# A change to a kernel

A Trainium2 kernel in raw Bass. Each change is traced through the code before it is run; then its result is given, and at the end why.

## The inputs

From the reference program:

~~~python
D_MODEL = 1024
BATCH = 1
SEQ = 256
DEPTH = 2
HEAD_DIM = 64
NSA_HEADS = 4
DIFF_HEADS = 4
FOX_HEADS = 8
NSA_WIDTH = NSA_HEADS * HEAD_DIM
DIFF_WIDTH = DIFF_HEADS * HEAD_DIM
FOX_WIDTH = FOX_HEADS * HEAD_DIM
MIX_WIDTH = NSA_WIDTH + DIFF_WIDTH + FOX_WIDTH
NSA_KV_HEADS = 1
NSA_GROUP = NSA_HEADS // NSA_KV_HEADS
NSA_BRANCHES = 3
CMP_BLOCK = 32
CMP_STRIDE = 16
CMP_HIDDEN = 256
SLC_BLOCK = 64
SLC_TOPK = 16
WINDOW = 512
DIFF_QK_DIM = HEAD_DIM // 2
DIFF_V_DIM = HEAD_DIM
D_FF = 2752
PLE_DIM = 256
ROPE_THETA = 10000.0
QUERY_BLOCK = 128
SLC_QUERY_BLOCK = 32
LN_EPS = 1e-5
NEG_BIG = -1e30
DEEPNORM_ALPHA = (2.0 * DEPTH) ** 0.25
DEEPNORM_BETA = (8.0 * DEPTH) ** -0.25
IN_SPLITS = (
    NSA_WIDTH,
    6 * NSA_KV_HEADS * HEAD_DIM,
    NSA_BRANCHES * NSA_HEADS,
    2 * DIFF_HEADS * DIFF_QK_DIM,
    2 * DIFF_HEADS * DIFF_QK_DIM,
    DIFF_HEADS * DIFF_V_DIM,
    FOX_WIDTH, FOX_WIDTH, FOX_WIDTH,
    FOX_HEADS,
)
IN_COLS = sum(IN_SPLITS)
N_MOD = 9
def setup_inputs(seed=0):
    out = dict(first_inputs(seed))
    for name, value in second_inputs(seed + 1).items():
        if name != "x":
            out[name + "_2"] = value
    return out
def setup_inputs(seed=0):
    import zlib
    import numpy as np
    out = dict(_drawn_inputs(seed))
    spreads = {}
    factors = {'fox_b_f': 51.448,
     'nsa_pos_k': 200.0,
     'nsa_pos_v': 200.0,
     'nsa_phi_k1': 28.798,
     'nsa_phi_k2': 28.361,
     'diff_lambda': 5.678,
     'diff_subln_g': 176.418,
     'ple_b_gate': 22.853,
     'conv_pw1_b_2': 8.0,
     'conv_dw_b_2': 6.09,
     'conv_ln_g_2': 3.005,
     'conv_ln_b_2': 8.0,
     'conv_pw2_b_2': 5.129,
     'attn_sink_2': 8.0,
     'nsa_phi_v1': 3.256,
     'nsa_phi_v2': 2.95}
    for name, (base, spread) in spreads.items():
        noise = np.random.default_rng([zlib.crc32(name.encode()), seed]).standard_normal(out[name].shape)
        drawn = base * np.exp(spread * noise) if base else spread * noise
        out[name] = __import__('jax').numpy.asarray(drawn.astype(out[name].dtype))
    for name, factor in factors.items():
        out[name] = (out[name] * factor).astype(out[name].dtype)
    return out
~~~

## The kernel

This version passes the check below. Parts that the changes do not touch are left out, as marked.

~~~python
import math
from contextlib import ExitStack
import numpy as np
import concourse.bass as bass
from concourse import mybir
P = 128
D = 1024
KT = D // P
S = 256
ST = S // P
DEPTH = 2
FF = 2816
FT = FF // P
Q = 512
RING = 11
# ... lines 16 to 22 left out
NC = (S - CMP_BLOCK) // CMP_STRIDE + 1
HID = 256
TAPS = 31
# ... lines 26 to 32 left out
AX = mybir.AxisListType
(T_CMP, T_KSLC, T_KWIN, T_FORGET, T_NQ, T_DQ, T_DK, T_FQ, T_FK) = (0, 1, 2, 3, 4, 6, 8, 10, 14)
PROJ_SCALE = [1.0, 1.0, 64 ** -0.5, 32 ** -0.5, 1.0, 64 ** -0.5, 64 ** -0.5, 1.0, 1.0]
V_SLC, V_WIN, V_DIFF, V_FOX, V_ALL = 0, 64, 128, 384, 896
def columns():
# ... lines 38 to 44 stand in the diff
                   (f"fox_b{l}", 1), (f"lam{l}", 4 * 32), (f"subln{l}", 64),
                   (f"ada_b{l}", NMOD * KT), (f"norm_g{l}", 3 * KT)]
    at, place = 0, {}
# ... lines 48 to 51 left out
def lay_constants(inp):
    place, width = columns()
    c = np.zeros((P, width), np.float32)
    def put(name, a, rows=slice(0, P)):
        s, w = place[name]
        c[rows, s:s + w] = a
# ... lines 58 to 80 left out
    ang = where * inv[p % 16][:, None]
    put("ax_cos", np.cos(ang))
    put("ax_sin", np.sin(ang) * np.where(p % 32 < 16, -1.0, 1.0)[:, None])
# ... lines 84 to 89 stand in the diff
    put("csil", np.stack([cols(inp["c_2"]), cols(inp["c_ctx_2"])], -1).reshape(P, KT * 2))
    put("final_g", cols(inp["final_g_2"]))
    put("sink", np.broadcast_to(inp["attn_sink_2"].reshape(1, 16), (P, 16)))
# ... lines 93 to 112 left out
def stream():
# ... lines 114 to 119 left out
    for l in range(DEPTH):
        yield from ffn(("ffn1", l))
        yield fills.pop()
# ... lines 123 to 130 stand in the diff
        yield from tiles(("w_out", l), KT)
        yield fills.pop()
        yield fills.pop()
# ... lines 134 to 215 left out
    at = 0
# ... lines 217 to 221 left out
    for kind, key, t, n, _ in items:
# ... lines 223 to 252 left out
        self.at = {}
    def __call__(self, sem, n=1):
        self.at[sem.name] = self.at.get(sem.name, 0) + n
        return self.at[sem.name]
    def now(self, sem):
        return self.at.get(sem.name, 0)
def build(nc, weights, consts, x_in, ctx_in, p_in, out, n_quarters):
# ... lines 260 to 262 left out
    with ExitStack() as stack:
        def sb(name, shape, dt=F32):
            return stack.enter_context(nc.sbuf_tensor(name, shape, dt))
        def sem(name):
            return stack.enter_context(nc.semaphore(name))
        ps = stack.enter_context(nc.psum_tensor("ps", [P, 8, 512], F32))
        raw = sb("raw", [P, RING, Q])
        high = sb("high", [P, RING, Q])
        low = sb("low", [P, RING, Q])
# ... lines 272 to 274 left out
        zh = sb("zh", [P, KT, 512])
        zl = sb("zl", [P, KT, 512])
# ... lines 277 to 288 left out
        kc = sb("kc", [P, NC])
        kc_t = sb("kc_t", [P, NC])
        vc_diag = sb("vc_diag", [P, 4 * 64])
# ... lines 292 to 297 stand in the diff
        subg = sb("subg", [P, 64])
        neg_max = sb("neg_max", [P, 32, 2])
        sums = sb("sums", [P, 32, 2])
        coef = sb("coef", [P, 32, 2])
# ... lines 302 to 310 left out
        proj = carve(0, 18, S)
        val = carve(4608, ST, V_ALL)
        probs = carve(6400, 3, 512)
        probs_t = carve(7936, 2, 512)
        heads = carve(8960, ST, D)
        forget = carve(11008, S)[0:8]
# ... lines 317 to 324 left out
        q_at = carve(0, KT, S)
        k_at = carve(2048, 2, 512)
        v_at = carve(3072, 4, 256)
        def c(name, rows=slice(0, P)):
            s, w = place[name]
            return cst[rows, s:s + w]
        def r(ap):
            return ap.bitcast(F32R)
# ... lines 333 to 357 left out
        proj_ready = sem("proj_ready")
        val_ready = sem("val_ready")
# ... lines 360 to 362 left out
        rope_ready = sem("rope_ready")
# ... lines 364 to 369 left out
        kc_swapped = sem("kc_swapped")
        kc_ready = sem("kc_ready")
# ... lines 372 to 377 stand in the diff
        cmp_in = sem("cmp_in")
        cmp_exp = sem("cmp_exp")
# ... lines 380 to 383 left out
        score_ready = sem("score_ready")
        max_ready = sem("max_ready")
        exp_done = sem("exp_done")
        sink_ready = sem("sink_ready")
        turned = sem("turned")
# ... lines 389 to 436 left out
            return ps[:, 4 + b, :].rearrange("p (t s) -> p t s", t=2)
        def halves(T):
# ... lines 439 to 444 stand in the diff
                for i in range(4):
                    maps = [(T_DQ + n, T_DK + n, 32 * i, 32, V_DIFF + 64 * (2 * n + i // 2), None) for n in range(2)]
                    jobs.append((t, maps, "diff0" if i % 2 == 0 else "diff1", 256 + 64 * (i // 2)))
                for kind, kt, vc in (("slc", T_KSLC, V_SLC), ("win", T_KWIN, V_WIN)):
                    for i in range(2):
                        maps = [(T_NQ + n, kt, 64 * i, 64, vc, None) for n in range(2)]
                        jobs.append((t, maps, kind, 64 * i))
                for m in range(2):
                    for i in range(2):
                        maps = [(T_FQ + 2 * m + n, T_FK + 2 * m + n, 64 * i, 64, V_FOX + 64 * (4 * m + 2 * n + i),
# ... lines 455 to 457 left out
        JOBS = mixer_jobs()
        JOBS2 = [(t, p, g, i) for t in range(ST) for p in range(2) for g in range(4) for i in range(2)]
        @block.sync
        def _(sp):
# ... lines 462 to 491 left out
        class PE:
# ... lines 493 to 511 left out
            def mm(self, out, lhsT, rhs, first, last, **kw):
                return nc.tensor.matmul(out, lhsT, rhs, start=first, stop=last, **kw)
            def mm3(self, out, lhsT, rhs, first, last, **kw):
                self.mm(out, r(lhsT[1]), r(rhs[0]), first, False, **kw)
                self.mm(out, r(lhsT[0]), r(rhs[1]), False, False, **kw)
                return self.mm(out, r(lhsT[0]), r(rhs[0]), False, last, **kw)
            def z(self, k, cols):
                return zh[:, k, cols], zl[:, k, cols]
            def quarter(self, lap=None):
                q, lo = self.q, self.split + 1
                assert not RAW[q]
                self.pe.wait_ge(low_ready, lo if lap is None else lap * (4 * STEPS) + lo)
                self.q += 1
                self.split += 1
                return high[:, q % RING, :], low[:, q % RING, :]
# ... lines 527 to 532 left out
            def done(self, mm):
                mm.then_inc(quarter_done, 1)
# ... lines 535 to 585 left out
                    m = nc.tensor.transpose(ps[:, bank, 2 * i:2 * i + 2], row_buf[:, i * P:i * P + P], c("ident", slice(0, 2))[:, 0:2])
# ... lines 587 to 624 left out
            def ple(self, l):
# ... lines 626 to 633 left out
                for k in range(2):
                    for a in range(2):
                        w = self.raw_quarter()
                        for i in range(4):
                            d = 4 * a + i
                            m = self.mm(y_tile(S, d), w[:, i * P:i * P + P], ple_p[:, l, k, :], k == 0 and d % 2 == 0, k == 1,
                                        skip_group_check=True)
# ... lines 641 to 645 left out
            def mixer(self, l):
# ... lines 647 to 649 left out
                for n in range(9):
                    if n >= 4:
                        pe.wait_ge(proj_ready, pr0 + n - 3)
                    for d in range(2):
# ... lines 654 to 661 left out
                        for t in range(ST):
                            for k in range(KT):
                                m = self.mm(ps[:, 7, 12 * t:12 * t + 12], x[:, k, t * P:t * P + P], wk[k][:, 32:44], k == 0, k == KT - 1)
                                if t == ST - 1 and k == KT - 2:
                                    self.done(m)
                        self.done(m)
# ... lines 668 to 673 stand in the diff
                for bank, (t, swap) in zip((4, 5, 6, 7), ((T_KSLC, "swap64"), (T_NQ, "swap64"), (T_DQ, "swap32"), (T_DK, "swap32"))):
                    self.mm(ps[:, bank, :], c(swap), proj[:, t:t + 2, :], True, True).then_inc(swapped, 1)
                pe.wait_ge(blocks_ready, seen(blocks_ready, 2))
                for n in range(CMP_BLOCK // 2):
                    w = self.raw_quarter()
                    for i in range(2):
                        m = self.mm(ps[0:2 * NC, 0, 0:HID], block_kv[:, 2 * n + i, :], w[:, i * HID:i * HID + HID],
# ... lines 681 to 694 stand in the diff
                m.then_inc(hid_turned, 1)
                two = [self.raw_quarter(), self.raw_quarter()]
# ... lines 697 to 701 left out
                pe.wait_ge(rope_ready, seen(rope_ready, 4))
# ... lines 703 to 707 left out
                self.mm(ps[:, 4, 0:NC], c("swap64"), kc[:], True, True).then_inc(kc_swapped, 1)
                pe.wait_ge(kc_ready, seen(kc_ready, 2))
                pe.wait_ge(val_ready, seen(val_ready, 1))
                for t in range(ST):
                    for h in (0, 2, 1, 3):
                        q = slice(64 * (h % 2), 64 * (h % 2) + 64)
                        at = (2 * t + h // 2) * 16
# ... lines 715 to 719 left out
                    m = nc.tensor.transpose(ps[:, 7, t * P:t * P + P], sc[:, t, :, :].rearrange("p a b -> p (a b)"), c("ident"))
                m.then_inc(cmp_turned, 1)
                self.fill(4, 3)
                pe.wait_ge(cmp_t, seen(cmp_t))
# ... lines 724 to 744 stand in the diff
                self.jobs(len(JOBS), 2, scores, blocks, lambda j, kb, v: val[:, kb, v:v + 64], lambda j: JOBS[j][0] + 1)
                self.turn_heads()
                self.square_product(S)
            def values(self, o, rows):
                for a in range(4):
                    h, lo = self.quarter()
                    for t in rows:
                        for i in range(2):
                            k = 2 * a + i
                            at = 256 * (t - rows[0])
                            m = self.mm3(o[:, at:at + 256], self.z(k, slice(t * P, t * P + P)), (h[:, i * 256:i * 256 + 256], lo[:, i * 256:i * 256 + 256]),
                                         k == 0 and at == 0, k == KT - 1, skip_group_check=True)
                    self.done(m)
# ... lines 758 to 778 stand in the diff
                        for i, (m, kb, at, v) in enumerate(blocks(a)):
                            o = self.mm(ps[:, 5 + a % 2, m * 64:m * 64 + 64], probs_t[:, a % 2, i * P:i * P + P], v_of(a, kb, v),
# ... lines 781 to 789 left out
                            o = nc.tensor.transpose(ps[:, 2 * t + b, i * P:i * P + P], heads[:, t, (4 * b + i) * P:(4 * b + i) * P + P], c("ident"))
# ... lines 791 to 814 left out
            def attention(self):
# ... lines 816 to 825 left out
                for a in range(4):
                    h, lo = self.quarter()
                    for t in range(4):
                        for i in range(2):
                            k = 2 * a + i
                            m = self.mm3(ps[:, 6 + t // 2, 256 * (t % 2):256 * (t % 2) + 256], self.z(k, slice(t * P, t * P + P)),
                                         (h[:, i * 256:i * 256 + 256], lo[:, i * 256:i * 256 + 256]), k == 0 and t % 2 == 0, k == KT - 1,
                                         skip_group_check=True)
                    self.done(m)
                pe.wait_ge(proj_ready, seen(proj_ready, 6))
                for n in range(4):
                    self.mm(ps[:, n, :], c("swapax"), q_at[:, 2 * n:2 * n + 2, :], True, True).then_inc(swapped, 1)
# ... lines 838 to 850 stand in the diff
                self.jobs(len(JOBS2), 1, scores, lambda j: [(0, kb, kb * P, None) for kb in range(4)], v_of, lambda j: 4)
                self.turn_heads()
# ... lines 853 to 856 left out
        def _(pe):
            stages(PE(pe))
        class Act:
# ... lines 860 to 866 left out
            def f(self, out, in_, func, **kw):
                return nc.scalar.activation(out, in_, func, **kw)
            def start(self):
                self.act.wait_ge(x_landed, 16)
            def high(self, lap=None):
# ... lines 872 to 876 left out
                at = 16 * (q // RING + 1)
                act.wait_ge(landed[q % RING], at if lap is None else lap * (16 * 4) + at)
                at = q - RING + 1 + RING
                act.wait_ge(quarter_done, at if lap is None else lap * (4 * STEPS) + at)
                self.f(r(high[:, q % RING, :]), raw[:, q % RING, :], ACT.Copy).then_inc(high_ready, 1)
# ... lines 882 to 884 left out
            def used(self, n):
                self.ahead(n)
                self.q += n
                self.act.wait_ge(quarter_done, self.q + RING)
            def split_x(self, T):
                if self.q:
                    self.ahead()
                for k in range(KT):
                    if self.q and k % 2 == 0:
                        self.act.wait_ge(res_ready, self.seen(res_ready))
                    self.f(r(zh[:, k, 0:T]), x[:, k, 0:T], ACT.Copy).then_inc(norm_ready, 1)
# ... lines 896 to 901 stand in the diff
                h0 = seen(hidden_ready, RING if seen.now(hidden_ready) == 0 else 0)
                self.ahead()
# ... lines 904 to 915 left out
                for f in range(FT):
# ... lines 917 to 919 left out
                    self.f(r(h_split[:, f % 2, 0, 0:T]), hidden[:, f, 0:T], ACT.Copy).then_inc(h_high, 1)
# ... lines 921 to 979 left out
            def ple(self, l):
                self.ahead(2)
                self.take_rows()
                for d in range(KT):
                    self.used(2)
                    self.f(square[:, d, 0:S], ps[:, d % 4, d // 4 * S:d // 4 * S + S], ACT.Sigmoid,
                           bias=c(f"ple_b{l}")[:, d:d + 1]).then_inc(sig_ready, 1)
# ... lines 987 to 991 left out
            def mixer(self, l):
# ... lines 993 to 995 left out
                for n in range(9):
                    self.used(4)
                    if n == 1:
                        self.f(proj[:, 2, :], ps[:, 1, 0:S], ACT.Copy)
                        self.f(proj[0:8, 3, :], ps[0:8, 1, S:512], ACT.Copy).then_inc(proj_ready, 1)
                        self.f(gates[:], ps[:, 7, 0:24], ACT.Sigmoid).then_inc(gates_ready, 1)
                    else:
                        self.f(proj[:, 2 * n:2 * n + 2, :], ps[:, n % 4, :], ACT.Copy, scale=PROJ_SCALE[n]).then_inc(proj_ready, 1)
# ... lines 1004 to 1007 left out
                self.f(fl[:, 1, :], fl[:, 0, :], ACT.Exp, scale=-1.0).then_inc(act_step, 1)
                act.wait_ge(act_step, seen(act_step))
                self.f(fl[:, 1, :], fl[:, 1, :], ACT.Ln, bias=c("eps", slice(0, 8))[:, 3:4]).then_inc(forget_act, 1)
# ... lines 1011 to 1021 stand in the diff
                self.f(sc[:].rearrange("p t h c -> p (t h) c")[:, :, 0:NC], sc[:].rearrange("p t h c -> p (t h) c")[:, :, 0:NC],
                       ACT.Exp).then_inc(cmp_exp, 1)
                self.fill(0, 1)
                act.wait_ge(cmp_turned, seen(cmp_turned))
                self.f(pc_t.rearrange("p t q -> p (t q)"), ps[:, 7, 0:S], ACT.Copy).then_inc(cmp_t, 1)
                self.take_rows()
                self.fill(4, 3)
                self.ahead()
                self.take_rows()
# ... lines 1031 to 1037 stand in the diff
                self.f(rms[:], rms[:], ACT.Sqrt, bias=c("eps")[:, 1:2], scale=1.0 / 64).then_inc(rms_act, 1)
                self.turn_heads()
                self.last_product()
# ... lines 1041 to 1046 left out
            def jobs(self, n, exps):
                act, seen = self.act, self.seen
                m0, t0 = seen.now(max_ready), seen.now(turned)
                for j in range(n):
                    act.wait_ge(max_ready, m0 + j + 1)
                    if j >= 3:
                        act.wait_ge(turned, t0 + j - 2)
# ... lines 1054 to 1064 left out
            def conv(self):
                act, seen = self.act, self.seen
                for n in range(KT):
# ... lines 1068 to 1072 left out
                    self.f(gated[:, n % 2, :], ps[:, 2 * (n % 2) + 1, :], ACT.Sigmoid,
                           bias=c("pw1_b")[:, KT + n:KT + n + 1]).then_inc(sig_ready, 1)
# ... lines 1075 to 1082 left out
                self.f(std[:], ps[:, 1, :], ACT.Sqrt, bias=c("eps")[:, 2:3]).then_inc(std_ready, 1)
                self.fill(6, 7)
                for k in range(KT):
                    act.wait_ge(scaled_ready, seen(scaled_ready))
                    self.f(conv_out[:, k, :], conv_out[:, k, :], ACT.Silu, bias=c("conv_ln_b")[:, k:k + 1]).then_inc(act_step, 1)
                    act.wait_ge(act_step, seen(act_step))
                    self.f(r(zh[:, k, :]), conv_out[:, k, :], ACT.Copy).then_inc(norm_ready, 1)
                self.take_rows()
                self.last_product()
            def attention(self):
                act, seen = self.act, self.seen
                for n in range(5):
                    self.used(4)
                    if n < 4:
                        self.f(q_at[:, 2 * n:2 * n + 2, :], ps[:, n, :], ACT.Copy, scale=64 ** -0.5).then_inc(proj_ready, 1)
                    else:
                        for d in range(2):
                            self.f(k_at[:, d, :], ps[:, 4 + d, :], ACT.Copy).then_inc(proj_ready, 1)
                self.used(4)
# ... lines 1102 to 1110 stand in the diff
                self.jobs(len(JOBS2), exps)
                self.turn_heads()
                self.last_product()
            def finish(self):
# ... lines 1115 to 1119 left out
                self.f(std[:, 0:S], ps[:, 0, 0:S], ACT.Sqrt, bias=c("eps")[:, 2:3]).then_inc(std_ready, 1)
        @block.scalar
        def _(act):
            stages(Act(act))
        class Dve:
# ... lines 1125 to 1128 left out
                self.n = 0
                self.fills = 0
                self.taken = 0
# ... lines 1132 to 1137 stand in the diff
                v.wait_ge(x_landed, 16)
            def link(self, ins):
                self.steps += 1
                ins.then_inc(dve_step, 1)
                self.dve.wait_ge(dve_step, self.steps)
            def low(self, lap=None):
# ... lines 1144 to 1148 left out
                self.dve.wait_ge(high_ready, self.n if lap is None else lap * (4 * STEPS) + self.n)
                self.tt(r(low[:, q % RING, :]), raw[:, q % RING, :], high[:, q % RING, :], ALU.subtract).then_inc(low_ready, 1)
# ... lines 1151 to 1153 left out
            def used(self, n):
                self.ahead(n)
                self.q += n
                self.dve.wait_ge(quarter_done, self.q + RING)
            def tt(self, out, a, b, op):
                return nc.vector.tensor_tensor(out, a, b, op)
# ... lines 1160 to 1291 left out
            def mixer(self, l):
# ... lines 1293 to 1297 left out
                nc.vector.tensor_reduce(lam_s[:, 0:2], lam_t[:].rearrange("p (a b) -> p a b", a=2), AX.X, ALU.add).then_inc(lam_in, 1)
                self.ts(subg[:], c(f"subln{l}"), 1.0 - lam_init, None, ALU.mult)
                v.wait_ge(proj_ready, seen(proj_ready, 2))
# ... lines 1301 to 1304 left out
                for half in range(2):
                    rows = slice(64 * half, 64 * half + 64)
# ... lines 1307 to 1309 left out
                    self.tt(block_kv[rows, :, NC * half:NC * half + NC], window, pos, ALU.add).then_inc(blocks_ready, 1)
                for n in range(7):
                    self.used(4)
# ... lines 1313 to 1318 stand in the diff
                self.rotate(proj[:, T_DQ:T_DQ + 2, :], 6, "diff")
                self.rotate(proj[:, T_DK:T_DK + 2, :], 7, "diff")
                v.wait_ge(forget_act, seen(forget_act))
                self.link(self.tt(fl[:, 3, :], fl[:, 1, :], fl[:, 2, :], ALU.subtract))
# ... lines 1323 to 1334 stand in the diff
                i.then_inc(kc_ready, 1)
                v.wait_ge(kc_swapped, seen(kc_swapped))
                self.link(self.tt(kc_t[:], ps[:, 4, 0:NC], c("kc_sin"), ALU.mult))
                self.link(self.tt(kc[:], kc[:], c("kc_cos"), ALU.mult))
                self.tt(kc[:], kc[:], kc_t[:], ALU.add).then_inc(kc_ready, 1)
                v.wait_ge(cmp_scores, seen(cmp_scores))
                add = c("cmp_add").rearrange("p (t c) -> p t c", t=ST).unsqueeze(2).broadcast_to([P, ST, 2, NC])
                for i in range(2):
                    src = ps[:, 5 + i, 0:64].rearrange("p (t s c) -> p t s c", t=ST, s=2)[:, :, :, 0:NC]
# ... lines 1344 to 1346 left out
                self.tt(s3, s3, cmp_m[:].unsqueeze(2).broadcast_to([P, 8, NC]), ALU.subtract).then_inc(cmp_in, 1)
# ... lines 1348 to 1358 left out
                self.ahead()
                v.wait_ge(cmp_out, seen(cmp_out))
# ... lines 1361 to 1370 stand in the diff
                    self.link(nc.vector.reciprocal(coef[:, j, :], sums[:, j, :]))
                    if kind in ("slc", "win"):
                        h = at // 64
                        self.link(self.tt(coef[:, j, :], coef[:, j, :], g[:, t, h:4:2, 1 if kind == "slc" else 2], ALU.mult))
                    if kind == "diff1":
                        self.link(self.ts(coef[:, j, :], coef[:, j, :], lam_s[:, 2:3], None, ALU.mult))
                    one = heads[:, t, at:at + 64]
                    dst = bass.AP(one.tensor, one.offset, [list(one.ap[0]), [P, 2], [1, 64]])
                    src = ps[:, 5 + b, 0:P].rearrange("p (m d) -> p m d", m=2)
                    cf = coef[:, j, :].unsqueeze(2).broadcast_to([P, 2, 64])
                    v.wait_ge(out_ready, seen(out_ready))
                    if kind in ("fox", "diff0"):
                        self.tt(dst, src, cf, ALU.mult).then_inc(out_taken, 1)
                    else:
                        half = tmp[:, 0, 0:P].rearrange("p (m d) -> p m d", m=2)
                        self.tt(half, src, cf, ALU.mult).then_inc(out_taken, 1)
                        v.wait_ge(out_taken, self.taken0 + j + 1)
                        self.link(self.tt(dst, dst, half, ALU.add))
                def copy(j, b):
                    n = 2 * (JOBS[j][0] + 1) * P
                    nc.vector.tensor_copy(probs_t[:, b, 0:n], ps[:, 3 + b, 0:n]).then_inc(probs_t_ready, 1)
# ... lines 1392 to 1397 left out
                nc.vector.tensor_reduce(rms[:].rearrange("p (t h) -> p t h", t=ST), sq, AX.X, ALU.add).then_inc(rms_in, 1)
# ... lines 1399 to 1406 left out
            def turn_heads(self):
                v, seen = self.dve, self.seen
                for t in range(ST):
                    for b in range(2):
                        v.wait_ge(heads_ready, seen(heads_ready))
                        rows = slice(t * P, t * P + P)
                        self.tt(r(zl[:, 4 * b:4 * b + 4, rows]), ps[:, 2 * t + b, :].rearrange("p (k q) -> p k q", k=4),
                                zh[:, 4 * b:4 * b + 4, rows], ALU.subtract).then_inc(in_ready, 1)
            def last_product(self):
                for n in range(4):
                    self.used(4)
            def jobs(self, n, maxima, copy, take):
# ... lines 1419 to 1433 stand in the diff
                v, seen = self.dve, self.seen
                for k, h, cols in pieces(T):
                    self.stt(x[:, k, cols], y_tile(T, k)[:, cols], mods[:, g, k, h:h + 1], x[:, k, cols], ALU.mult, ALU.add).then_inc(res_ready, 1)
                v.wait_ge(res_ready, seen(res_ready, KT * T // S))
            def conv(self):
# ... lines 1439 to 1444 left out
                for n in range(KT):
# ... lines 1446 to 1453 left out
                    for t in range(1, TAPS):
                        last = t == TAPS - 1
                        dst = conv_out[:, n, :].rearrange("p (a s) -> p a s", a=2) if last else acc
# ... lines 1457 to 1475 left out
                for k in range(KT):
                    v.wait_ge(norm_ready, seen(norm_ready))
                    self.tt(r(zl[:, k, :]), conv_out[:, k, :], zh[:, k, :], ALU.subtract).then_inc(in_ready, 1)
# ... lines 1479 to 1488 left out
            def attention(self):
# ... lines 1490 to 1492 left out
                v.wait_ge(proj_ready, seen(proj_ready, 6))
                self.ahead()
# ... lines 1495 to 1504 stand in the diff
                def take(j, b):
                    t, p, g, i = JOBS2[j]
                    h = 4 * (2 * p + i) + g
                    v.wait_ge(sink_ready, seen(sink_ready))
                    self.link(self.tt(sums[:, j, 0:1], sums[:, j, 0:1], sink_e[:, j:j + 1], ALU.add))
                    self.link(nc.vector.reciprocal(coef[:, j, 1:2], sums[:, j, 0:1]))
                    v.wait_ge(out_ready, seen(out_ready))
                    self.ts(heads[:, t, 64 * h:64 * h + 64], ps[:, 5 + b, 0:64], coef[:, j, 1:2], None, ALU.mult).then_inc(out_taken, 1)
                self.jobs(len(JOBS2), maxima, copy, take)
                self.ts(rms[:, 0:1], coef[:, 0, 0:1], 1.0, None, ALU.mult).then_inc(heads_whole, 1)
# ... lines 1515 to 1524 left out
        def _(dve):
            stages(Dve(dve))
        @block.gpsimd
        def _(pool):
# ... lines 1529 to 1554 left out
~~~

## The check

Each version is built for the chip and then run in the instruction-level simulator with its race detector on. The run must end, and the outputs must be finite and agree with the reference within bounds. A version can fail by a data race, a semaphore race, a deadlock, NaN or inf, wrong values, a read of memory that it has not written, or a refusal by the build. The simulator fills memory that was never written with NaN and refuses most reads of bytes that still belong to an earlier tile.

## Change 1, to the kernel above

~~~diff
--- before.py
+++ after.py
@@ -38,7 +38,7 @@
     widths = [("ident", P), ("swap64", P), ("swap32", P), ("swapax", P), ("mean", P), ("low", P), ("high", P),
               ("nsa_cos", S), ("nsa_sin", S), ("diff_cos", S), ("diff_sin", S), ("ax_cos", S), ("ax_sin", S),
               ("cmp_add", ST * NC), ("cmp_mul", ST * NC), ("kc_cos", NC), ("kc_sin", NC),
-              ("eps", 4), ("csil", KT * 2), ("final_g", KT), ("sink", 16), ("conv_w", KT * TAPS),
+              ("eps", 4), ("pick", 8), ("csil", KT * 2), ("final_g", KT), ("sink", 16), ("conv_w", KT * TAPS),
               ("conv_b", KT), ("conv_ln_g", KT), ("conv_ln_b", KT), ("pw1_b", 2 * KT), ("pw2_b", KT)]
     for l in range(DEPTH):
         widths += [(f"ln_g{l}", 3 * KT), (f"ln_b{l}", 3 * KT), (f"ple_b{l}", KT), (f"pos{l}", CMP_BLOCK),
@@ -84,6 +84,7 @@
     seen = (ends[None, None, :] <= np.arange(S).reshape(ST, P).T[:, :, None])
     put("cmp_add", np.where(seen, 0.0, NEG).reshape(P, ST * NC))
     put("cmp_mul", np.where(seen, 1.0, 0.0).reshape(P, ST * NC))
+    put("pick", (p[:, None] % 32 == np.arange(8)[None, :]).astype(np.float32))
     put("eps", np.array([4e-5, 1e-5, 1e-6, 1.0], np.float32))
     def cols(a):
         return a.reshape(-1, P).T
@@ -123,8 +124,8 @@
         yield fills.pop()
         yield from (("tile", ("w_in", l), t, 2, t == T_FORGET) for t in range(18))
         yield from (("values", ("w_v", l), t, 4, False) for t in range(3))
+        yield ("tile", ("w_v", l), 6, 2, False)
         yield ("phi", l, 0, 16, True)
-        yield ("tile", ("w_v", l), 6, 2, False)
         yield ("phi2", l, 0, 2, True)
         yield fills.pop()
         yield fills.pop()
@@ -292,6 +293,11 @@
         sc = sb("sc", [P, ST, 4, PITCH])
         cmp_m = sb("cmp_m", [P, 8])
         cmp_s = sb("cmp_s", [P, 8])
+        ident_r = sb("ident_r", [P, P])
+        low_r = sb("low_r", [P, P])
+        high_r = sb("high_r", [P, P])
+        pick_r = sb("pick_r", [64, 8])
+        forget_r = sb("forget_r", [64, S])
         gates = sb("gates", [P, ST, 12])
         lam_t = sb("lam_t", [P, 64])
         lam_s = sb("lam_s", [P, 4])
@@ -372,6 +378,13 @@
         forget_in = sem("forget_in")
         forget_act = sem("forget_act")
         forget_ready = sem("forget_ready")
+        forget_high = sem("forget_high")
+        forget_low = sem("forget_low")
+        cmp_taken = sem("cmp_taken")
+        qk_high = sem("qk_high")
+        qk_low = sem("qk_low")
+        masks_ready = sem("masks_ready")
+        forget_cleared = sem("forget_cleared")
         lam_in = sem("lam_in")
         lam_act = sem("lam_act")
         cmp_scores = sem("cmp_scores")
@@ -439,6 +452,17 @@
             return [slice(i, i + S) for i in range(0, T, S)]
         def pieces(T):
             return [(k, h, cols) for k in range(KT) for h, cols in enumerate(halves(T))]
+        ROPED = (T_KSLC, T_NQ, T_DQ, T_DK)
+        FOXES = (T_FQ, T_FQ + 2, T_FK, T_FK + 2)
+        def halves_at(z, t, n=1):
+            if t >= T_FQ:
+                return z[:, t - T_FQ:t - T_FQ + n, S:512]
+            at = 2 * ROPED.index(t if t in ROPED else t - 1) + (t not in ROPED)
+            return z[:, at:at + n, 0:S]
+        def score_bank(j):
+            return (0, 1, 2, 7)[j % 4]
+        def flat(z):
+            return z[:].rearrange("p a b -> p (a b)")
         def mixer_jobs():
             jobs = []
             for t in range(ST):
@@ -668,6 +692,15 @@
                 for n in range(3):
                     pe.wait_ge(proj_ready, pr0 + 9 + n - 3)
                     self.values(ps[:, (9 + n) % 4, :], range(ST))
+                pe.wait_ge(val_ready, seen.now(val_ready) + 2)
+                for a in range(2):
+                    h, lo = self.quarter()
+                    for t in range(ST):
+                        for i in range(4):
+                            k = 4 * a + i
+                            m = self.mm3(ps[:, 1 + t, 0:P], self.z(k, slice(t * P, t * P + P)), (h[:, i * P:i * P + P], lo[:, i * P:i * P + P]),
+                                         k == 0, k == KT - 1)
+                    self.done(m)
                 pe.wait_ge(proj_ready, seen(proj_ready, 9))
                 pe.wait_ge(gates_ready, seen(gates_ready))
                 self.fills_out()
@@ -681,14 +714,6 @@
                                     n == 0 and i == 0, n == CMP_BLOCK // 2 - 1 and i == 1)
                     self.done(m)
                 pe.wait_ge(val_ready, seen(val_ready, 3))
-                for a in range(2):
-                    h, lo = self.quarter()
-                    for t in range(ST):
-                        for i in range(4):
-                            k = 4 * a + i
-                            m = self.mm3(ps[:, 1 + t, 0:P], self.z(k, slice(t * P, t * P + P)), (h[:, i * P:i * P + P], lo[:, i * P:i * P + P]),
-                                         k == 0, k == KT - 1)
-                    self.done(m)
                 pe.wait_ge(gelu_ready, seen(gelu_ready))
                 for h in range(2):
                     m = nc.tensor.transpose(ps[:, 0, 2 * NC * h:2 * NC * h + 2 * NC], hid_r[:, h * P:h * P + P], c("ident", slice(0, 2 * NC))[:, 0:2 * NC])
@@ -724,21 +749,35 @@
                 for t in range(ST):
                     m = self.mm(ps[:, 7, t * 256:t * 256 + 256], pc_t[:, t, :], vc_diag[:], True, True)
                 m.then_inc(cmp_out, 1)
-                pe.wait_ge(forget_ready, seen(forget_ready))
+                pe.wait_ge(forget_low, seen(forget_low))
+                pe.wait_ge(qk_low, seen(qk_low, 8))
+                if l == 0:
+                    pe.wait_ge(masks_ready, 3)
                 self.fills_out()
-                def scores(j, bank):
-                    t, maps, _, _ = JOBS[j]
+                def scores(first):
+                    if first == 2:
+                        pe.wait_ge(cmp_taken, l + 1)
+                    pair = (first, first + 1)
+                    t = JOBS[first][0]
                     kw = (t + 1) * P
-                    for m, (qt, kt, p0, wd, _, fh) in enumerate(maps):
-                        rows = slice(p0, p0 + wd)
-                        at = m * S
-                        self.mm(ps[:, bank, at:at + kw], proj[rows, qt, t * P:t * P + P], proj[rows, kt, 0:kw],
-                                True, False, skip_group_check=True)
-                        if fh is not None:
-                            self.mm(ps[:, bank, at:at + kw], c("ident", slice(0, 8))[:, fh:fh + 1].broadcast_to([8, P]), forget[:, 0:kw],
-                                    False, False, skip_group_check=True)
-                        o = self.mm(ps[:, bank, at + t * P:at + kw], c("ident"), c("low"), False, True, skip_group_check=True)
-                    o.then_inc(score_ready, 1)
+                    own = slice(t * P, t * P + P)
+                    for m in range(2):
+                        for n, (a, b) in enumerate(((zh, zh), (zl, zh), (zh, zl))):
+                            for j in pair:
+                                qt, kt, p0, wd, _, _ = JOBS[j][1][m]
+                                rows = slice(p0, p0 + wd)
+                                self.mm(ps[:, score_bank(j), m * S:m * S + kw], r(halves_at(a, qt)[rows, 0, own]), r(halves_at(b, kt)[rows, 0, 0:kw]),
+                                        m == 0 and n == 0, False, skip_group_check=True)
+                    for j in pair:
+                        for m in range(2):
+                            fh = JOBS[j][1][m][5]
+                            if fh is not None:
+                                self.mm(ps[:, score_bank(j), m * S:m * S + kw], r(pick_r[:, fh:fh + 1].broadcast_to([64, P])), r(forget_r[:, 0:kw]),
+                                        False, False, skip_group_check=True)
+                    for j in pair:
+                        both = ps[:, score_bank(j), :].rearrange("p (m k) -> p m k", m=2)[:, :, t * P:kw]
+                        self.mm(both, r(ident_r[:]), r(low_r[:].unsqueeze(1).broadcast_to([P, 2, P])), False, True,
+                                skip_group_check=True).then_inc(score_ready, 1)
                 def blocks(j):
                     t, maps, _, _ = JOBS[j]
                     return [(m, kb, m * S + kb * P, v) for m, (_, _, _, _, v, _) in enumerate(maps) for kb in range(t + 1)]
@@ -758,21 +797,21 @@
             def jobs(self, n, maps, scores, blocks, v_of, kbs):
                 pe, seen = self.pe, self.seen
                 e0, p0, o0 = seen.now(exp_done), seen.now(probs_t_ready), seen.now(out_taken)
-                for j in range(n + 2):
-                    if j < n:
-                        if j >= 3:
+                for j in range(n + 3):
+                    if j < n and j % 2 == 0:
+                        if j >= 4:
                             pe.wait_ge(exp_done, e0 + maps * (j - 2))
-                        scores(j, j % 3)
-                    if 1 <= j <= n:
-                        a = j - 1
+                        scores(j)
+                    if 2 <= j <= n + 1:
+                        a = j - 2
                         pe.wait_ge(exp_done, e0 + maps * (a + 1))
                         if a >= 2:
                             pe.wait_ge(probs_t_ready, p0 + a - 1)
                         for i, (m, kb, at, v) in enumerate(blocks(a)):
                             o = nc.tensor.transpose(ps[:, 3 + a % 2, i * P:i * P + P], probs[:, a % 3, at:at + P], c("ident"))
                         o.then_inc(turned, 1)
-                    if j >= 2:
-                        a = j - 2
+                    if j >= 3:
+                        a = j - 3
                         pe.wait_ge(probs_t_ready, p0 + a + 1)
                         if a >= 2:
                             pe.wait_ge(out_taken, o0 + a - 1)
@@ -838,13 +877,20 @@
                 self.mm(ps[:, 4, :], c("swapax"), k_at[:, :, 0:S], True, True).then_inc(swapped, 1)
                 pe.wait_ge(val_ready, seen(val_ready, 1))
                 pe.wait_ge(rope_ready, seen(rope_ready, 5))
-                def scores(j, bank):
-                    t, p, g, i = JOBS2[j]
-                    rows = slice(64 * i, 64 * i + 64)
-                    self.mm(ps[:, bank, :], q_at[rows, 4 * p + g, t * P:t * P + P], k_at[rows, p, :], True, False, skip_group_check=True)
-                    o = self.mm(ps[:, bank, P:2 * P] if t == 0 else ps[:, bank, 0:P], c("ident"), c("low" if t == 0 else "high"),
-                                False, True, skip_group_check=True)
-                    o.then_inc(score_ready, 1)
+                pe.wait_ge(qk_low, seen(qk_low, 6))
+                def scores(first):
+                    pair = (first, first + 1)
+                    for n, (a, b) in enumerate(((zh, zh), (zl, zh), (zh, zl))):
+                        for j in pair:
+                            t, p, g, i = JOBS2[j]
+                            rows = slice(64 * i, 64 * i + 64)
+                            at = S * (4 * p + g) + t * P
+                            self.mm(ps[:, score_bank(j), :], r(flat(a)[rows, at:at + P]), r(flat(b)[rows, 2048 + 512 * p:2048 + 512 * p + 512]),
+                                    n == 0, False, skip_group_check=True)
+                    for j in pair:
+                        t = JOBS2[j][0]
+                        self.mm(ps[:, score_bank(j), P:2 * P] if t == 0 else ps[:, score_bank(j), 0:P], r(ident_r[:]), r((low_r if t == 0 else high_r)[:]),
+                                False, True, skip_group_check=True).then_inc(score_ready, 1)
                 def v_of(j, kb, v):
                     t, p, g, i = JOBS2[j]
                     return v_at[:, kb, 64 * (2 * p + i):64 * (2 * p + i) + 64]
@@ -896,6 +942,9 @@
                 if not self.q:
                     self.ahead()
                     self.act.wait_ge(consts_landed, 16)
+                    for dst, src in ((ident_r, "ident"), (low_r, "low"), (high_r, "high")):
+                        self.f(r(dst[:]), c(src), ACT.Copy).then_inc(masks_ready, 1)
+                    self.f(r(pick_r[:]), c("pick", slice(0, 64)), ACT.Copy)
                     self.f(cs[:].rearrange("p k c -> p (k c)"), c("csil"), ACT.Silu).then_inc(cs_ready, 1)
             def ffn(self, T):
                 act, seen = self.act, self.seen
@@ -1011,11 +1060,21 @@
                 act.wait_ge(lam_in, seen(lam_in))
                 self.f(lam_s[:, 0:2], lam_s[:, 0:2], ACT.Exp).then_inc(lam_act, 1)
                 self.used(12)
+                act.wait_ge(proj_ready, seen(proj_ready, 9))
+                for t in FOXES:
+                    self.f(r(halves_at(zh, t, 2)), proj[:, t:t + 2, :], ACT.Copy).then_inc(qk_high, 1)
+                self.used(2)
+                for t in ROPED:
+                    act.wait_ge(rope_ready, seen(rope_ready))
+                    self.f(r(halves_at(zh, t, 2)), proj[:, t:t + 2, :], ACT.Copy).then_inc(qk_high, 1)
+                act.wait_ge(forget_ready, seen(forget_ready))
+                act.wait_ge(forget_cleared, 1)
+                self.f(r(forget_r[0:8, :]), forget, ACT.Copy).then_inc(forget_high, 1)
                 self.used(16)
                 self.f(hid_r, ps[0:2 * NC, 0, 0:HID], ACT.Gelu_apprx_tanh).then_inc(gelu_ready, 1)
                 act.wait_ge(hid_turned, seen(hid_turned))
                 self.f(hid[:].rearrange("p a b -> p (a b)"), ps[:, 0, 0:4 * NC], ACT.Copy).then_inc(hid_ready, 1)
-                self.used(3)
+                self.used(1)
                 self.f(kc[:], ps[:, 3, 0:NC], ACT.Copy).then_inc(kc_raw, 1)
                 self.q += 1
                 act.wait_ge(cmp_in, seen(cmp_in))
@@ -1031,7 +1090,7 @@
                 def exps(j, b):
                     t, maps, _, _ = JOBS[j]
                     for m in range(2):
-                        self.f(probs[:, b, m * S:m * S + (t + 1) * P], ps[:, b, m * S:m * S + (t + 1) * P], ACT.Exp,
+                        self.f(probs[:, b, m * S:m * S + (t + 1) * P], ps[:, score_bank(j), m * S:m * S + (t + 1) * P], ACT.Exp,
                                bias=neg_max[:, j, m:m + 1], accum_out=sums[:, j, m:m + 1]).then_inc(exp_done, 1)
                 self.jobs(len(JOBS), exps)
                 act.wait_ge(rms_in, seen(rms_in))
@@ -1102,9 +1161,16 @@
                 for i in range(2):
                     ins = self.f(v_at[:, 2 * i:2 * i + 2, :], ps[:, 6 + i, :], ACT.Copy)
                 ins.then_inc(val_ready, 1)
+                for n in range(5):
+                    act.wait_ge(rope_ready, seen(rope_ready))
+                    if n < 4:
+                        self.f(r(flat(zh)[:, 512 * n:512 * n + 512]), q_at[:, 2 * n:2 * n + 2, :].rearrange("p a b -> p (a b)"), ACT.Copy).then_inc(qk_high, 1)
+                    else:
+                        for d in range(2):
+                            self.f(r(flat(zh)[:, 2048 + 512 * d:2560 + 512 * d]), k_at[:, d, :], ACT.Copy).then_inc(qk_high, 1)
                 self.ahead()
                 def exps(j, b):
-                    self.f(probs[:, b, :], ps[:, b, :], ACT.Exp, bias=neg_max[:, j, 0:1], accum_out=sums[:, j, 0:1]).then_inc(exp_done, 1)
+                    self.f(probs[:, b, :], ps[:, score_bank(j), :], ACT.Exp, bias=neg_max[:, j, 0:1], accum_out=sums[:, j, 0:1]).then_inc(exp_done, 1)
                     t, p, g, i = JOBS2[j]
                     h = 4 * (2 * p + i) + g
                     self.f(sink_e[:, j:j + 1], c("sink")[:, h:h + 1], ACT.Exp, bias=neg_max[:, j, 0:1]).then_inc(sink_ready, 1)
@@ -1132,6 +1198,7 @@
             def start(self):
                 v = self.dve
                 nc.vector.memset(gated[:, :, :], 0.0).then_inc(hidden_ready, RING)
+                nc.vector.memset(forget_r[:], 0.0).then_inc(forget_cleared, 1)
                 nc.vector.memset(row_buf[:, :], 0.0).then_inc(quarter_done, RING)
                 for buf in (block_kv, hid4, vc_diag, sc):
                     self.link(nc.vector.memset(buf[:], 0.0))
@@ -1313,6 +1380,8 @@
                 for n in range(3):
                     self.used(4)
                     nc.vector.tensor_copy(val[:, :, 256 * n:256 * n + 256], ps[:, (9 + n) % 4, :].rearrange("p (r m) -> p r m", r=2)).then_inc(val_ready, 1)
+                self.used(2)
+                nc.vector.tensor_copy(val[:, :, 768:896], ps[:, 1:3, 0:P]).then_inc(val_ready, 1)
                 v.wait_ge(proj_ready, seen(proj_ready, 7))
                 self.rotate(proj[:, T_KSLC:T_KSLC + 2, :], 4, "nsa")
                 self.rotate(proj[:, T_NQ:T_NQ + 2, :], 5, "nsa")
@@ -1323,12 +1392,15 @@
                 nc.vector.tensor_tensor_scan(forget, fl[:, 3, :], fl[:, 3, :], 0.0, ALU.add, ALU.bypass).then_inc(forget_ready, 1)
                 v.wait_ge(lam_act, seen(lam_act))
                 self.link(self.stt(lam_s[:, 2:3], lam_s[:, 1:2], -lam_init, lam_s[:, 0:1], ALU.add, ALU.subtract))
+                for t in FOXES + ROPED:
+                    v.wait_ge(qk_high, seen(qk_high))
+                    self.tt(r(halves_at(zl, t, 2)), proj[:, t:t + 2, :], halves_at(zh, t, 2), ALU.subtract).then_inc(qk_low, 1)
+                v.wait_ge(forget_high, seen(forget_high))
+                self.tt(r(forget_r[32:40, :]), forget, forget_r[0:8, :], ALU.subtract).then_inc(forget_low, 1)
                 self.used(16)
                 self.ahead(2)
                 v.wait_ge(hid_ready, seen(hid_ready))
                 nc.vector.tensor_copy(hid4[:, :, :, 0:NC], hid[:, :, NC:2 * NC].unsqueeze(2).broadcast_to([P, 2, 4, NC])).then_inc(hid4_ready, 1)
-                self.used(2)
-                nc.vector.tensor_copy(val[:, :, 768:896], ps[:, 1:3, 0:P]).then_inc(val_ready, 1)
                 self.used(2)
                 for h in range(4):
                     i = nc.vector.tensor_copy(vc_diag[32 * h:32 * h + 32, 64 * h:64 * h + 64], ps[32 * h:32 * h + 32, 5, 0:64])
@@ -1361,10 +1433,11 @@
                 for t in range(ST):
                     i = self.tt(heads[:, t, 0:256].rearrange("p (h d) -> p h d", h=4), ps[:, 7, t * 256:t * 256 + 256].rearrange("p (h d) -> p h d", h=4),
                                 cmp_s[:, 4 * t:4 * t + 4].unsqueeze(2).broadcast_to([P, 4, 64]), ALU.mult)
-                self.link(i)
+                i.then_inc(cmp_taken, 1)
+                v.wait_ge(cmp_taken, seen(cmp_taken))
                 def maxima(j, b):
                     t = JOBS[j][0]
-                    nc.vector.tensor_reduce(neg_max[:, j, :], ps[:, b, :].rearrange("p (m k) -> p m k", m=2)[:, :, 0:(t + 1) * P],
+                    nc.vector.tensor_reduce(neg_max[:, j, :], ps[:, score_bank(j), :].rearrange("p (m k) -> p m k", m=2)[:, :, 0:(t + 1) * P],
                                             AX.X, ALU.max, negate=True).then_inc(max_ready, 1)
                 def take(j, b):
                     t, maps, kind, at = JOBS[j]
@@ -1419,15 +1492,15 @@
                 v, seen = self.dve, self.seen
                 s0, t0 = seen.now(score_ready), seen.now(turned)
                 self.taken0 = seen.now(out_taken)
-                for j in range(n + 2):
+                for j in range(n + 3):
                     if j < n:
                         v.wait_ge(score_ready, s0 + j + 1)
                         maxima(j, j % 3)
-                    if 1 <= j <= n:
-                        v.wait_ge(turned, t0 + j)
-                        copy(j - 1, (j - 1) % 2)
-                    if j >= 2:
-                        take(j - 2, (j - 2) % 2)
+                    if 2 <= j <= n + 1:
+                        v.wait_ge(turned, t0 + j - 1)
+                        copy(j - 2, (j - 2) % 2)
+                    if j >= 3:
+                        take(j - 3, (j - 3) % 2)
                 v.wait_ge(out_taken, seen(out_taken, n))
                 seen(score_ready, n), seen(turned, n)
             def residual(self, T, g):
@@ -1495,10 +1568,15 @@
                 for n in range(4):
                     self.rotate(q_at[:, 2 * n:2 * n + 2, :], n, "ax")
                 self.rotate(k_at[:, :, 0:S], 4, "ax")
+                for n in range(6):
+                    v.wait_ge(qk_high, seen(qk_high))
+                    at = slice(512 * n, 512 * n + 512)
+                    src = q_at[:, 2 * n:2 * n + 2, :].rearrange("p a b -> p (a b)") if n < 4 else k_at[:, n - 4, :]
+                    self.tt(r(flat(zl)[:, at]), src, flat(zh)[:, at], ALU.subtract).then_inc(qk_low, 1)
                 def maxima(j, b):
                     t, p, g, i = JOBS2[j]
                     h = 4 * (2 * p + i) + g
-                    self.link(nc.vector.tensor_reduce(coef[:, j, 0:1], ps[:, b, :], AX.X, ALU.max))
+                    self.link(nc.vector.tensor_reduce(coef[:, j, 0:1], ps[:, score_bank(j), :], AX.X, ALU.max))
                     self.ts(neg_max[:, j, 0:1], coef[:, j, 0:1], c("sink")[:, h:h + 1], -1.0, ALU.max, ALU.mult).then_inc(max_ready, 1)
                 def copy(j, b):
                     nc.vector.tensor_copy(probs_t[:, b, :], ps[:, 3 + b, :]).then_inc(probs_t_ready, 1)
~~~

### Trace

1. Hunks in order.
- `columns`/`lay_constants`: new constant `pick`, 8 wide.
- `stream`: w_v tile 6 (2 quarters) moves before phi (16 raw quarters).
- New SBUF: `ident_r`, `low_r`, `high_r`, `pick_r`, `forget_r`. Seven new semaphores.
- Helpers `halves_at`, `score_bank` (banks 0, 1, 2, 7), `flat`.
- PE mixer: w_v 6 moved up into banks 1 and 2; scores issued in pairs from zh/zl as fp32r; jobs loop has n+3 trips.
- PE attention: scores from zh/zl after a qk_low wait.
- Act: mask copies; zh copies with qk_high in mixer and attention; `used` counts 12, 2, 16, 1; exps read `score_bank(j)`.
- DVE: memset of `forget_r`; zl subtractions with qk_low; the val copy moved; cmp_taken; jobs loop n+3; attention zl subtractions after the rotations.

2. Quarter order in the mixer. The stream is now 12 values, 2 w_v, 16 phi, 2 phi2. PE: values, two `self.quarter()`, sixteen raw, two raw. Act: `used(12)`, `used(2)`, `used(16)`, `used(1)`, `self.q += 1`. DVE: 3 x `used(4)`, `used(2)`, `used(16)`, `used(2)`. All sum to 32, in stream order.

3. Banks 1 and 2 under w_v 6. Values n=0, 1, 2 go to banks 1, 2, 3. `pe.wait_ge(val_ready, seen.now(val_ready) + 2)` means DVE has copied out banks 1 and 2. The fourth val_ready is met by the later `seen(val_ready, 3)` plus `seen(val_ready, 1)`. Scores in banks 1 and 2 come after that wait.

4. Is z overwritten while still read? ROPED copies go to zh[:, 0:8, 0:S], which holds z. Act's preceding `self.used(2)` waits until quarter_done covers w_v 6, the last z reader printed before phi. FOXES go to zh[:, 0:8, S:512], outside z's 0:S. DVE writes zl only after qk_high. Indices: T=1, 4, 6, 8 give 0, 2, 4, 6, and T=2 gives 1. No overlap.

5. Mixer cross waits. Act waits rope_ready four times, then forget_ready. DVE reaches the rotations after its `used(2)`, with swapped coming from PE, and makes forget after forget_act, which Act gave earlier. lam_act is also given earlier. DVE then waits qk_high eight times: FOXES first, ROPED second, as Act issues them. No printed `ahead` of DVE sits between its `used(2)` and these waits, and the next 16 quarters are raw. This chain runs.

6. `pick_r` has no increment of its own. Act is strict FIFO per the Trainium skill's ScalarE/VectorE queue statement on the PSUM page, and PE waits forget_low, which descends from Act's much later forget_high. `pick` rows 0..7 and 32..39 meet forget high and low; the rest of `forget_r` is zeroed by the memset, and Act waits forget_cleared. DVE inputs both start at partition 0. The memset is written as plain F32 and read as F32R; the Trainium skill does not say whether a builder objects.

7. Score pairs. JOBS per t is 4 + 4 + 4 = 12, so each pair has one t and one kind. At j=0 banks 0 and 1; at j=2 banks 2 and 7 after cmp_taken l+1; at j=4 a wait for e0+2*2, exps 0 and 1, frees banks 0 and 1. `start` is true only for m=0, n=0 in each bank; map 1 then finds its bits clear and overwrites, as the PSUM page states. The mask output for t=1 is columns 128:256 of both maps.

8. Jobs pipeline. DVE j=2 waits score 3, then turned 1; PE gives both at j=2, turned 1 after exp 0. PE j=3 turns job 1 and multiplies job 0 after probs_t 1. Act exps 3 wait for turned 1. Before PE's transpose of job a, PV a-2 has issued, so copy a may reuse its slot. Last trip j=n+2 has a=n-1. The loop closes without a cycle.

9. Attention, new Act order: `ins.then_inc(val_ready, 1)`, then `for n in range(5): act.wait_ge(rope_ready, seen(rope_ready))` with the zh copies, and only then `self.ahead()`. In the old code `self.ahead()` followed val_ready at once. DVE's order: `v.wait_ge(proj_ready, seen(proj_ready, 6))`, `self.ahead()`, then the rotations that give rope_ready. Can DVE's `ahead` finish without Act's?

10. What `ahead` does. Its body is left out in both classes (lines 882 to 884 and 1151 to 1153, three lines each). The printed pieces bound it: `used(n)` calls `self.ahead(n)`, then `self.q += n`, then waits quarter_done. Act's `high` for quarter q waits for `q - RING + 1 + RING`, so quarter q-11 must be done. A call with no argument after `used(4)` would be empty unless its default reaches beyond `used`'s own n; a reach of RING fits exactly, since the newest slot then needs only quarters already waited for. DVE's `low` waits `self.dve.wait_ge(high_ready, ...)` for each split quarter.

11. Numbers, counting from attention's first quarter. Act takes 5 x `used(4)` and one more `used(4)`: q = 24, highs issued through quarter 23 if `ahead(n)` reaches no further than its own n. DVE, by the same stream, should be at q = 24 too (its three lines 1490 to 1492 are left out; no printed line elsewhere in its attention consumes them). DVE's `ahead()` then wants lows for quarters 24 to 34. The next consumer printed is `last_product`, 16 quarters taken as 4 x `used(4)`, with no fill between on Act; the product of split heads uses split quarters. High 24 is then issued only by Act's `self.ahead()`.

12. So Act stands at its first attention rope_ready wait. DVE stands in `ahead` at high_ready for quarter 24, before the first `self.rotate(q_at...)`. PE gives its swapped increments and stops at `seen(rope_ready, 5)`. The awaited rope_ready comes only from rotations behind DVE's stop, and the awaited high only from code behind Act's stop. That is a cycle.

13. Does anything break it? Act's last `ahead` before attention reaches at most 11 quarters from attention's start, below 24. The mixer escapes since its DVE `ahead()` comes after the qk_low work. Remaining: attention's zh copies follow the last z quarter through `used(4)`; qk_high counts 4 + 2 = 6 on both sides; k at 2048 + 512p stays inside 4096. Nothing else stands out.

14. Weighing. The mixer's moves hold on the printed lines. The attention cycle is met on every schedule if `ahead()` reaches beyond the quarters that `used(4)` has already covered. A builder objection to the F32 memset behind an F32R read is possible but unsupported. The forecast is a hang in attention: Act waits for rope_ready, DVE for high_ready.

Verdict before the run: it deadlocks (chance of passing: 15 in 100).

### Result

The version failed with a data race.

~~~text
PsumBankConflict: PSUM bank conflict (core 0): PE WRITE(ps) and the earlier PE WRITE(ps) both use PSUM bank 1, partitions 0-31, and nothing orders them: the earlier instruction is PE instruction #2413 and engine PE is only synchronized with PE instructions through #2395. PSUM collision: two Tensor Engine matmuls from different row tiles (stationary operands at SBUF partitions 64 and 0, tiling mode 64x128) write the same PSUM bank quadrant (partitions 0-127 and 0-127) without ordering. The PE array runs different row tiles of one tiling mode concurrently; on trn2 this is NRT error 1004 (PSUM_COLLISION) at 4 or more fp32 columns per matmul and silently wrong sums at 1-2 columns.
Prior Instruction I-4415 :  PE Matmult out=[dt.float32@ps_set+768:[[4096, 128], [1, 128]]] in=[dt.float32r@zl_set+264960:[[4096, 64], [1, 128]], dt.float32r@zh_set+262912:[[4096, 64], [1, 128]]] start_tensor_calc=False stop_tensor_calc=False tile_size=(64, 128) tile_position=(64, 0) 
Current Instruction I-4418 :  PE Matmult out=[dt.float32@ps_set+512:[[4096, 128], [1, 128]]] in=[dt.float32r@forget_r_set:[[256, 64], [1, 128]], dt.float32r@pick_r_set+1:[[8, 64], [0, 128]]] start_tensor_calc=False stop_tensor_calc=False tile_size=(64, 128) tile_position=(0, 0) 
~~~

## Trying a fix

The message names two PE writes to bank 1. I-4415, at `ps` +768 (column 256), is map 1's `(zh, zl)` product of JOBS[9] at `t` = 0, on rows 64:128. I-4418, at +512, is that job's map 0 forget product with `fh` = 1. Its 64-row `pick_r` and `forget_r` put it on row tile 0 of the same 64x128 mode, so queue order does not separate the writes. Even fox jobs share tile 0; every odd one collides. The sum must leave that mode: 128 rows, like the masks, with zeros below. Duplicating forget rows at partition 64 would need extra writes. The attention scores have no such product. Step 12's cycle lies further on, likely since `ahead` is unprinted: Act's `self.ahead()` must precede its `rope_ready` waits.

~~~diff
--- before.py
+++ after.py
@@ -297,6 +297,6 @@
         low_r = sb("low_r", [P, P])
         high_r = sb("high_r", [P, P])
-        pick_r = sb("pick_r", [64, 8])
-        forget_r = sb("forget_r", [64, S])
+        pick_r = sb("pick_r", [P, 8])
+        forget_r = sb("forget_r", [P, S])
         gates = sb("gates", [P, ST, 12])
         lam_t = sb("lam_t", [P, 64])
@@ -773,5 +773,5 @@
                             fh = JOBS[j][1][m][5]
                             if fh is not None:
-                                self.mm(ps[:, score_bank(j), m * S:m * S + kw], r(pick_r[:, fh:fh + 1].broadcast_to([64, P])), r(forget_r[:, 0:kw]),
+                                self.mm(ps[:, score_bank(j), m * S:m * S + kw], r(pick_r[:, fh:fh + 1].broadcast_to([P, P])), r(forget_r[:, 0:kw]),
                                         False, False, skip_group_check=True)
                     for j in pair:
@@ -945,5 +945,5 @@
                     for dst, src in ((ident_r, "ident"), (low_r, "low"), (high_r, "high")):
                         self.f(r(dst[:]), c(src), ACT.Copy).then_inc(masks_ready, 1)
-                    self.f(r(pick_r[:]), c("pick", slice(0, 64)), ACT.Copy)
+                    self.f(r(pick_r[:]), c("pick"), ACT.Copy)
                     self.f(cs[:].rearrange("p k c -> p (k c)"), c("csil"), ACT.Silu).then_inc(cs_ready, 1)
             def ffn(self, T):
@@ -1162,4 +1162,5 @@
                     ins = self.f(v_at[:, 2 * i:2 * i + 2, :], ps[:, 6 + i, :], ACT.Copy)
                 ins.then_inc(val_ready, 1)
+                self.ahead()
                 for n in range(5):
                     act.wait_ge(rope_ready, seen(rope_ready))
@@ -1169,5 +1170,4 @@
                         for d in range(2):
                             self.f(r(flat(zh)[:, 2048 + 512 * d:2560 + 512 * d]), k_at[:, d, :], ACT.Copy).then_inc(qk_high, 1)
-                self.ahead()
                 def exps(j, b):
                     self.f(probs[:, b, :], ps[:, score_bank(j), :], ACT.Exp, bias=neg_max[:, j, 0:1], accum_out=sums[:, j, 0:1]).then_inc(exp_done, 1)
~~~

The forget product becomes a 128-row matmul, as the mask product already is after the 64-row jobs 4 to 7, which ran. `pick` has ones at rows 64 to 71 and 96 to 103, but the full memset leaves `forget_r` zero there. Neither tile grows per partition. If step 12's cycle is there, moving Act's `self.ahead()` back behind `val_ready` lets DVE reach its rotations. Still open are unprinted helpers, numerical bounds and the attention stage, which the first run had likely not reached. Chance of passing: 72 in 100.

The patched version passed the check.

The run confirms the race's repair, though not on a chip: a 128-row forget product leaves the 64x128 mode. It cures the fault, giving up the forget product's 64-row tile. "must leave that mode" is too strong: the same row tile, or a wait that orders the two writes, would do. "must precede its `rope_ready` waits" is a guess at the unprinted `ahead`.

## Why change 1 failed

The rule stands in the message and on the PSUM page of the Trainium skill: different row tiles of one tiling mode must not write one bank and quadrant at once, and disjoint columns do not help. Before the change the bias used `c("ident", slice(0, 8))`, 8 rows of plain fp32, likely in another tiling mode. A chip is at risk too, though no run shows whether these two would overlap there.

The trace in hindsight. Step 7 missed the fault. It checked banks, exp waits and `start` for the pairs, but never asked which partitions each product into a bank starts from. Step 6 wrote that `pick` rows 0..7 and 32..39 meet the forget parts, without setting this beside the fox jobs' `64 * i, 64`. So step 13's "Nothing else stands out" and step 14's "The mixer's moves hold on the printed lines" are false. Step 7 also said that each pair has one kind, but the diff pairs hold a `diff0` and a `diff1` job; the failure does not rest on that.

Steps 10 to 12 built a deadlock on a guessed reach, "a reach of RING fits exactly", for `ahead()`, whose body is not printed. Step 11 then assumed DVE's q equals 24 as well. No run bears the cycle out: the first stopped at the race, and the patched version moved Act's `self.ahead()` in the same try as the race's repair. A conditional guess should not have set the forecast.

To carry over. When a matmul that writes a PSUM bank is given a new row count or start partition, list the row tile and tile size of every other matmul into that bank × quadrant that no wait orders against it. Where the tiling mode is the same, require one row tile, or a wait or an explicit drain that orders the two writes.
